# Re-timing the opening phase: DMA order, the step where the Fourier-table products are formed, transpose order of the input pieces, and a split parameter transpose

A Trainium2 kernel in Tile, reviewed for correctness before it was run.

## The reference

~~~python
import jax, jax.numpy as jnp
from jax import lax
import numpy as np
D_MODEL = 2048
BATCH = 1
SEQ = 512
DEPTH = 1
GRID_W = 64
CTX_LEN = 256
MIX_WIDTH = D_MODEL
FOURIER_WIDTH = MIX_WIDTH // 2
LRU_WIDTH = MIX_WIDTH - FOURIER_WIDTH
FOURIER_GROUPS = 4
FOURIER_GROUP_DIM = FOURIER_WIDTH // FOURIER_GROUPS
LRU_HEADS = 4
LRU_HEAD_DIM = LRU_WIDTH // LRU_HEADS
CONV_WIDTH = 4
CONV_LEFT = 2
LRU_C = 8.0
FFN_MULT = 256
D_FF = ((8 * D_MODEL + 3 * FFN_MULT - 1) // (3 * FFN_MULT)) * FFN_MULT
IN_COLS = FOURIER_WIDTH + 2 * LRU_WIDTH
N_MOD = 6
N_NORMS = 4
EPS = 1e-6
kernel_name = "hybrid_fourier_rglru_dit_block"
def rms_norm(x, g):
    xf = x.astype(jnp.float32)
    y = xf * lax.rsqrt(jnp.mean(xf * xf, axis=-1, keepdims=True) + EPS)
    return (y * g.astype(jnp.float32)).astype(x.dtype)
def modulate(h, shift, scale):
    return h * (1 + scale) + shift
def fourier_grid(u, w_four):
    bsz, length, _ = u.shape
    rows = length // GRID_W
    uf = u.astype(jnp.float32).reshape(bsz, rows, GRID_W, FOURIER_GROUPS, FOURIER_GROUP_DIM)
    z = jnp.fft.fftn(uf, axes=(1, 2, 4), norm="ortho").real
    z = z.reshape(bsz, length, FOURIER_GROUPS, FOURIER_GROUP_DIM).astype(u.dtype)
    return jnp.einsum("blgi,gij->blgj", z, w_four).reshape(bsz, length, FOURIER_WIDTH)
def fourier_seq(u, w_four):
    bsz, length, _ = u.shape
    uf = u.astype(jnp.float32).reshape(bsz, length, FOURIER_GROUPS, FOURIER_GROUP_DIM)
    z = jnp.fft.fftn(uf, axes=(1, 3), norm="ortho").real.astype(u.dtype)
    return jnp.einsum("blgi,gij->blgj", z, w_four).reshape(bsz, length, FOURIER_WIDTH)
def centred_depthwise_conv(u, w_conv, b_conv):
    length = u.shape[1]
    up = jnp.pad(u, ((0, 0), (CONV_LEFT, CONV_WIDTH - 1 - CONV_LEFT), (0, 0)))
    out = b_conv
    for k in range(CONV_WIDTH):
        out = out + w_conv[k] * up[:, k:k + length]
    return out
def rglru_coeffs(u, w_gates, b_gates, lam):
    bsz, length, _ = u.shape
    uh = u.reshape(bsz, length, LRU_HEADS, LRU_HEAD_DIM)
    gates = jnp.einsum("blhi,ghij->gblhj", uh, w_gates).reshape(2, bsz, length, LRU_WIDTH)
    gates = gates.astype(jnp.float32) + b_gates[:, None, None, :].astype(jnp.float32)
    r = jax.nn.sigmoid(gates[0])
    i = jax.nn.sigmoid(gates[1])
    log_a = -LRU_C * r * jax.nn.softplus(-lam.astype(jnp.float32))
    a = jnp.exp(log_a)
    x_in = jnp.sqrt(-jnp.expm1(2.0 * log_a)) * (i * u.astype(jnp.float32))
    return a, x_in
def _affine_combine(e1, e2):
    a1, b1 = e1
    a2, b2 = e2
    return a1 * a2, a2 * b1 + b2
def linear_scan(a, bx, h0):
    bx = bx.at[:, 0].add(a[:, 0] * h0)
    _, h = lax.associative_scan(_affine_combine, (a, bx), axis=1)
    return h
def mixing_sublayer(h_lat, h_ctx, w_in, w_four, conv_w, conv_b, lru_w, lru_b, lru_lam, w_out, with_ctx_out):
    split_at = (FOURIER_WIDTH, FOURIER_WIDTH + LRU_WIDTH)
    f_lat, r_lat, g_lat = jnp.split(h_lat @ w_in, split_at, axis=-1)
    f_ctx, r_ctx, g_ctx = jnp.split(h_ctx @ w_in, split_at, axis=-1)
    r_lat = centred_depthwise_conv(r_lat, conv_w, conv_b)
    r_ctx = centred_depthwise_conv(r_ctx, conv_w, conv_b)
    rec_lat, rec_ctx = [], []
    for d in range(2):
        a_c, b_c = rglru_coeffs(r_ctx, lru_w[d], lru_b[d], lru_lam[d])
        a_l, b_l = rglru_coeffs(r_lat, lru_w[d], lru_b[d], lru_lam[d])
        if d == 1:
            a_c, b_c, a_l, b_l = (jnp.flip(t, axis=1) for t in (a_c, b_c, a_l, b_l))
        h_c = linear_scan(a_c, b_c, jnp.zeros_like(a_c[:, 0]))
        h_l = linear_scan(a_l, b_l, h_c[:, -1])
        if d == 1:
            h_c, h_l = jnp.flip(h_c, axis=1), jnp.flip(h_l, axis=1)
        rec_lat.append(h_l)
        rec_ctx.append(h_c)
    rec_l = (rec_lat[0] + rec_lat[1]).astype(h_lat.dtype)
    y_lat = jnp.concatenate([fourier_grid(f_lat, w_four), jax.nn.gelu(g_lat) * rec_l], axis=-1) @ w_out
    if not with_ctx_out:
        return y_lat, None
    rec_c = (rec_ctx[0] + rec_ctx[1]).astype(h_ctx.dtype)
    y_ctx = jnp.concatenate([fourier_seq(f_ctx, w_four), jax.nn.gelu(g_ctx) * rec_c], axis=-1) @ w_out
    return y_lat, y_ctx
def swiglu(h, w_ffn_in, w_ffn_out):
    g, u = jnp.split(h @ w_ffn_in, 2, axis=-1)
    return (jax.nn.silu(g) * u) @ w_ffn_out
def setup_inputs(seed: int = 0) -> dict:
    key = jax.random.key(seed)
    ks = jax.random.split(key, 17)
    f32 = jnp.float32
    x = jax.random.normal(ks[0], (BATCH, SEQ, D_MODEL), f32)
    c = jax.random.normal(ks[1], (BATCH, D_MODEL), f32)
    ctx = jax.random.normal(ks[2], (BATCH, CTX_LEN, D_MODEL), f32)
    c_ctx = jax.random.normal(ks[3], (D_MODEL,), f32)
    w_ada = jax.random.normal(ks[4], (DEPTH, D_MODEL, N_MOD * D_MODEL), f32) * (0.5 * D_MODEL ** -0.5)
    b_ada = 0.02 * jax.random.normal(ks[5], (DEPTH, N_MOD * D_MODEL), f32)
    norm_g = 1.0 + 0.01 * jax.random.normal(ks[6], (DEPTH, N_NORMS, D_MODEL), f32)
    w_in = jax.random.normal(ks[7], (DEPTH, D_MODEL, IN_COLS), f32) * D_MODEL ** -0.5
    w_four = jax.random.normal(ks[8], (DEPTH, FOURIER_GROUPS, FOURIER_GROUP_DIM, FOURIER_GROUP_DIM), f32) * FOURIER_GROUP_DIM ** -0.5
    conv_w = jax.random.normal(ks[9], (DEPTH, CONV_WIDTH, LRU_WIDTH), f32) * CONV_WIDTH ** -0.5
    conv_b = 0.01 * jax.random.normal(ks[10], (DEPTH, LRU_WIDTH), f32)
    lru_w = jax.random.normal(ks[11], (DEPTH, 2, 2, LRU_HEADS, LRU_HEAD_DIM, LRU_HEAD_DIM), f32) * LRU_HEAD_DIM ** -0.5
    lru_b = 0.01 * jax.random.normal(ks[12], (DEPTH, 2, 2, LRU_WIDTH), f32)
    a_c = jax.random.uniform(ks[13], (DEPTH, 2, LRU_WIDTH), f32, minval=0.9, maxval=0.999)
    s = a_c ** (1.0 / LRU_C)
    lru_lam = jnp.log(s) - jnp.log1p(-s)
    w_out = jax.random.normal(ks[14], (DEPTH, MIX_WIDTH, D_MODEL), f32) * MIX_WIDTH ** -0.5
    w_ffn_in = jax.random.normal(ks[15], (DEPTH, D_MODEL, 2 * D_FF), f32) * D_MODEL ** -0.5
    w_ffn_out = jax.random.normal(ks[16], (DEPTH, D_FF, D_MODEL), f32) * D_FF ** -0.5
    return {"x": x, "c": c, "ctx": ctx, "c_ctx": c_ctx, "w_ada": w_ada, "b_ada": b_ada,
            "norm_g": norm_g, "w_in": w_in, "w_four": w_four, "conv_w": conv_w, "conv_b": conv_b,
            "lru_w": lru_w, "lru_b": lru_b, "lru_lam": lru_lam, "w_out": w_out,
            "w_ffn_in": w_ffn_in, "w_ffn_out": w_ffn_out}
def reference(x, c, ctx, c_ctx, w_ada, b_ada, norm_g, w_in, w_four, conv_w, conv_b,
              lru_w, lru_b, lru_lam, w_out, w_ffn_in, w_ffn_out):
    mod_lat = jnp.einsum("bd,ldm->lbm", jax.nn.silu(c), w_ada) + b_ada[:, None, :]
    mod_ctx = jnp.einsum("d,ldm->lm", jax.nn.silu(c_ctx), w_ada) + b_ada
    for layer in range(DEPTH):
        last = layer == DEPTH - 1
        ml = jnp.split(mod_lat[layer][:, None, :], N_MOD, axis=-1)
        mc = jnp.split(mod_ctx[layer][None, None, :], N_MOD, axis=-1)
        g = norm_g[layer]
        h_lat = modulate(rms_norm(x, g[0]), ml[0], ml[1])
        h_ctx = modulate(rms_norm(ctx, g[0]), mc[0], mc[1])
        y_lat, y_ctx = mixing_sublayer(h_lat, h_ctx, w_in[layer], w_four[layer], conv_w[layer], conv_b[layer],
                                       lru_w[layer], lru_b[layer], lru_lam[layer], w_out[layer],
                                       not last)
        x = x + ml[2] * rms_norm(y_lat, g[1])
        f_lat = swiglu(modulate(rms_norm(x, g[2]), ml[3], ml[4]), w_ffn_in[layer], w_ffn_out[layer])
        x = x + ml[5] * rms_norm(f_lat, g[3])
        if not last:
            ctx = ctx + mc[2] * rms_norm(y_ctx, g[1])
            f_ctx = swiglu(modulate(rms_norm(ctx, g[2]), mc[3], mc[4]), w_ffn_in[layer], w_ffn_out[layer])
            ctx = ctx + mc[5] * rms_norm(f_ctx, g[3])
    return x
_drawn_inputs = setup_inputs
def setup_inputs(seed=0):
    import zlib
    import numpy as np
    out = dict(_drawn_inputs(seed))
    spreads = {}
    factors = {'ctx': 2.811, 'norm_g': 8.0, 'conv_b': 5.586, 'lru_b': 31.847}
    for name, (base, spread) in spreads.items():
        noise = np.random.default_rng([zlib.crc32(name.encode()), seed]).standard_normal(out[name].shape)
        drawn = base * np.exp(spread * noise) if base else spread * noise
        out[name] = __import__('jax').numpy.asarray(drawn.astype(out[name].dtype))
    for name, factor in factors.items():
        out[name] = (out[name] * factor).astype(out[name].dtype)
    return out
~~~

## The kernel before

This version passed the check below.

Parts that the change does not touch are left out, as marked.

~~~python
import math
from collections import deque
from contextlib import ExitStack
import numpy as np
import concourse.bass as bass
import concourse.tile as tile
from concourse import mybir
from concourse._compat import with_exitstack
from concourse.masks import make_identity
F32 = mybir.dt.float32
F32R = mybir.dt.float32r
AF = mybir.ActivationFunctionType
OP = mybir.AluOpType
P = 128
D = 2048
KT = 16
SEQ = 512
CTX = 256
NE, NO = 258, 254
DFF = 5632
EPS = 1e-6
KN = {'p2k': 1, 'lord': 0, 'lag': 3, 'cws': 0, 'xo': 'xNcxxxcx..XX.X...C......X...C.C..C.X...X', 'xd': 3, 'order': 'xxsscxssxxxxxsssccc', 'TL': 3, 'TS': 7, 'Q7': 1.75, 'nA': 8, 'nB': 5, 'nX': 9, 'nO': 9, 'nE': 4, 'laA': 1, 'raA': 6, 'laB': 1, 'raB': 3, 'laO': 3, 'raO': 7, 'Q1': 3, 'Q2': 1.0, 'Q3': 0, 'Q4': 0, 'Q5': 3.0, 'Q6': 0.25, 'early': 3, 'tail': 'acb0de1f2', 'steps': 27, 'shift': 1, 'l1': 2000, 'vC': 0.1, 'pA': -100, 'vO': 0.0, 'fe2': 800, 'ap': -300, 't4': -300, 'gvO': -2000, 'sq': 2000, 'pO': 30, 'gvC': -2000, 'pX': -100, 'pC': -30, 'gvX': -30, 'xp': 300, 'pG': -800, 'p1': 100, 'tb': -30, 'gp': 2000, 'gvB': -30, 'vF': 0.25, 'hcp': -2000, 'mc': 800, 'rp': -800, 'vA': 0.25, 'gvF': -300, 'T2': 800, 'fs': 300, 'T5': -100, 'gvD': -100, 'op': -30, 'hp': 30, 'ni': 300, 'vB': 0.25, 'ysp': 300, 'T4': 800, 'gvR': 300, 'T1': -30, 'fi': 300, 'gvA': 800, 'T3': -800, 'pD': 800}
C_BADA, C_C, C_NG, C_CW, C_CB, C_LAM, C_LB, C_END = 0, 96, 128, 192, 224, 232, 248, 280
def _tables():
    j = np.arange(256)
    i = np.arange(128)
    ang = 2 * np.pi * ((j[:, None] * i[None, :]) % 256) / 256
    cc = np.concatenate([np.cos(ang), np.sin(ang)], axis=1)
    ext = np.zeros((256, 4, 128))
    for g in range(4):
        ext[:, g, g] = (-1.0) ** j
        ext[:, g, 4 + g] = (-1.0) ** j
    even = [(r, c) for r in (1, 2, 3) for c in range(64)] + [(r, c) for r in (0, 4) for c in range(33)]
    odd = [(r, c) for r in (1, 2, 3) for c in range(64)] + [(r, c) for r in (0, 4) for c in range(1, 32)]
    def phase(a):
        a = np.array(a)
        return 2 * np.pi * ((8 * a[:, None, 0] * a[None, :, 0] + a[:, None, 1] * a[None, :, 1]) % 64) / 64
    s = 1 / math.sqrt(SEQ * 256)
    wt = np.array([1.0 if (r in (0, 4) and c in (0, 32)) else 2.0 for r, c in even])
    cg = np.cos(phase(even)) * wt[:, None] * s
    sg = np.sin(phase(odd)) * 2 * s
    cg = cg.reshape(3, 86, NE).transpose(1, 0, 2)
    sgp = np.zeros((2, 128, NO))
    sgp[0] = sg[:128]
    sgp[1, :126] = sg[128:]
    sgp = sgp.transpose(1, 0, 2)
    f = lambda a: np.ascontiguousarray(a.astype(np.float32))
    return {"t_cc": f(cc), "t_ext": f(ext.reshape(256, 512)), "t_cg": f(cg.reshape(86, 3 * NE)),
            "t_sg": f(sgp.reshape(128, 2 * NO))}
class Load:
    def __init__(self):
        self.t = {"V": 0.0, "A": 0.0, "T": 0.0}
        self.last, self.even = None, True
class Eng:
    def __init__(self, eng, kind, load):
        self._e, self._k, self._l = eng, kind, load
    def __getattr__(self, name):
        fn = getattr(self._e, name)
        if name == "dma_start":
            return fn
        def call(out, *args, **kw):
            n = int(np.prod(out.shape[1:]))
            if self._k == "A":
                c = 225 + 0.833 * n + 93 * sum(hasattr(kw.get(x), "shape") for x in ("scale", "bias"))
            elif self._k == "V":
                c = 70 + (0.6 if name in ("tensor_copy", "tensor_scalar", "memset") else 1.13) * n
            else:
                c = max(0.4214 * n, 55.0)
            self._l.t[self._k] += c
            ins = fn(out, *args, **kw)
# ... lines 71 to 74 left out
class Stream:
# ... lines 76 to 88 left out
    def dma(self, upto):
        while self.nd < min(upto, self.lim):
            it = self.items[self.nd]
            it[2] = it[4]() if it[4] else self.alloc([1024], name="raw")
            for dst, src in it[0]:
                ins = it[3].dma_start(dst(it[2]), src)
                if it[4] and self.nu:
                    self.late(ins)
            self.nd += 1
    def prep(self, upto):
# ... lines 99 to 113 left out
def block_kernel(ctx, tc, a, out, dump=None):
    nc = tc.nc
    dump = dump or (lambda name, ap: None)
    cst = ctx.enter_context(tc.tile_pool(name="cst", bufs=1))
    pools = {}
    def open_pools(side, *specs):
        stack = ExitStack()
        for n, names in specs:
            first = names.split()[0]
            cnt[0] += 1
            po = stack.enter_context(tc.tile_pool(name=f"{first}_pool{cnt[0]}", bufs=n, side=side, reuse_waits="tile"))
# ... lines 125 to 127 left out
    RAW, WH = "raw gr", "wh wl fh fl"
    cnt = [0]
    ctx.enter_context(open_pools("left", (2, "ga al cpad j tt ws ext"),
                                 (18, "hh hlo xT Tn stg tb cw rows junk F thw tlw mz mxh mxl h2h h2l G y2")))
    sc = open_pools("left", (8, "x ch clo"))
    sp_ = open_pools("right", (KN["nA"], RAW), (16 - KN["nA"], WH), (6, "c cT"))
    pst = ExitStack()
    def psum(stack, name, n):
        return stack.enter_context(tc.tile_pool(name=name, bufs=n, space=bass.MemoryType.PSUM, reuse_waits="tile"))
    ps, ps2 = psum(pst, "psa", 3), psum(pst, "psh", 2)
    dr = ctx.enter_context(tc.tile_pool(name="dr", bufs=1, space=bass.MemoryType.DRAM))
    load = Load()
    V, A, T = Eng(nc.vector, "V", load), Eng(nc.scalar, "A", load), Eng(nc.tensor, "T", load)
    G = nc.gpsimd
    def st(shape, dt=F32, name="s"):
        cnt[0] += 1
        return pools[name].tile([P] + list(shape), dt, name=f"{name}{cnt[0]}", tag="s")
    def bank(name="b"):
        cnt[0] += 1
        return ps.tile([P, 1024], F32, name=f"{name}{cnt[0]}", tag="b")
    def half(name):
        cnt[0] += 1
        return ps2.tile([P, 512], F32, name=f"{name}{cnt[0]}", tag="h")
    def bank4(name="b"):
        return [bank(name), bank(name)]
    def b4(pair, i):
        return pair[i // 2][:, (i % 2) * 512:(i % 2 + 1) * 512]
# ... lines 155 to 190 left out
    def late(ins, last=None):
        tc.add_manual_dep(ins.ins, last or load.last, mybir.DependencyInfo(mybir.DependencyClass.NoSync, mybir.DependencyReason.DATA),
                          reason="not early")
    fill, owed = deque(), [0.0]
    def tick(n=0.0):
# ... lines 196 to 201 left out
    S = Stream(nc, st)
    S.pr, S.key, S.late = prq, "A", late
    act_d = dr.tile([KN["early"] * P, 1024], F32, name="act_d")
    ap_d = dr.tile([22 * P, 2 * 7 * 256], F32, name="ap_d")
    u_d = dr.tile([1024, 768], F32, name="u_d")
    rec_d = dr.tile([1024, SEQ], F32, name="rec_d")
    gelu_d = dr.tile([1024, SEQ], F32, name="gelu_d")
    x1_d = dr.tile([SEQ, D], F32, name="x1_d")
    cw_d = dr.tile([2 * P + 8, 1024], F32, name="cw_d")
    sil = cst.tile([P, 32], F32, name="sil")
# ... lines 212 to 215 left out
    def table_prep(n):
        def go(raw):
            hi = st([1024], F32R, "tb")
            if n == 0:
                lo = st([1024], F32R, "tb")
                split(raw[:, 0:512], hi[:, 0:512], lo[:, 0:512])
                return tuple(x[:, 0:512].rearrange("p (k c) -> p k c", k=2) for x in (hi, lo))
# ... lines 223 to 245 left out
    def first_steps():
        g = 0
        for s in range(72):
            yield s, range(g, 64) if s == 71 else range(g, max(g, min(64, s - 7 - KN["lag"])))
            g = max(g, min(64, s - 7 - KN["lag"]))
    for s, go in first_steps():
        if s == KN["cws"]:
            S.add([(lambda raw: raw[:, 0:512].rearrange("p (k c) -> p k c", k=2), a["t_cc"].rearrange("(k p) c -> p k c", p=P))],
                  table_prep(0))
# ... lines 255 to 280 left out
    LRU_STEPS = [min(32, max(0, n - KN["shift"]) * 32 // KN["steps"]) for n in range(33)]
# ... lines 282 to 293 left out
    OUT = [(2, k) for k in (4, 5, 6, 7, 0, 1, 2, 3)] + [(q, k) for q in (3, 0, 1, 0, 1) for k in range(8)]
    for qd, kq in OUT:
        wunit(wo, kq * 256, 2, qd * 512, 512)
    FCOL = {1: 0, 2: DFF}
    def ff_src(c, nm, i):
        r0, c0 = (int(nm[1]) - 1) * 1024 + i * 512, FCOL[int(nm[0])] + c * 256
        return a["w_ffn_in"][r0:r0 + 512, c0:c0 + 256].rearrange("(k p) c -> p k c", p=P)
    for c in range(KN["early"]):
        for nm in ("11", "12"):
            for i in range(2):
                S.add([(kv(4), ff_src(c, nm, i))], split_to((4, 256)))
    S.end()
    NS = 22
# ... lines 307 to 346 left out
    def t3(c):
# ... lines 348 to 350 left out
        return go
    def t4(c):
        def go(raw):
            r = w_split(raw)
            with prq("t4"):
                V.tensor_tensor(Tw[c], Tw[c], raw, op=OP.add)
            return r
# ... lines 358 to 365 left out
    for c in range(NS):
        S.add([(act_in(2), aps(c, 4, 6))], act_ops(2), None, lambda: st([1024], name="gr"))
        S.add([(whole, blk(1, 1, c))], t3(c))
        S.add([(whole, blk(2, 1, c))], t4(c))
    for c in range(NS):
        if c % 2 == 0:
# ... lines 372 to 375 left out
    def gload(i):
        if i < len(gmods) and i not in graw:
# ... lines 378 to 380 left out
            if S.key == "O":
                late(ins)
    def gstep(i):
        def go():
# ... lines 385 to 398 left out
    rows, m34 = {}, cst.tile([P, 3, KT], F32, name="m34")
    @prio("gr")
    def g_rows(m, h):
        g = rows[m, h] = st([1024], name="G")
        src = a["norm_g"][m - 1 if m == 2 else 3:m if m == 2 else 4, h * 1024:(h + 1) * 1024]
        late(G.dma_start(g, bass.AP(tensor=src.tensor, offset=src.offset, ap=[[0, P], [1, 1024]])))
        b, acc = bank("gr"), gacc.pop(h)
        for c in range(2):
            cs = slice(c * 512, (c + 1) * 512)
            T.matmul(b[:, cs], ones, acc[:, cs], start=True, stop=True)
        if m == 5 and h:
            V.scalar_tensor_tensor(g, b, -1.0, g, op0=OP.mult, op1=OP.mult)
        else:
            V.tensor_tensor(g, b, g, op=OP.mult)
    @prio("gr")
    def g_cols(m, h):
        b, acc = bank("gc"), gacc.pop(h)
        for j in range(8):
            T.matmul(b[:, 2 * j:2 * j + 2], acc[:, j * P:(j + 1) * P], ones[:, 0:2], start=j == 0, stop=j == 7, skip_group_check=True)
        V.tensor_copy(m34[:, m - 3, h * 8:(h + 1) * 8], b[:, 0:16].rearrange("p (j s) -> p j s", s=2)[:, :, 0])
    xt = [[st([1024], name="x") for _ in range(2)] for _ in range(4)]
    ct = [[st([1024], name="c") for _ in range(2)] for _ in range(2)]
    st1, st2, st3 = st([P], name="stg"), st([P], name="stg"), st([P], name="stg")
    sel = cst.tile([P, 2], F32, name="sel")
    c32 = st([KT, 32], name="cpad")
    for dst, src in ((st1[0:96, :], a["b_ada"]), (st1[96:112, :], a["c"]), (st1[112:128, :], a["c_ctx"]),
                     (st2[0:64, :], a["norm_g"]), (st2[64:96, :], a["conv_w"]), (st2[96:104, :], a["conv_b"]),
                     (st2[104:120, :], a["lru_lam"]), (st3[0:32, :], a["lru_b"])):
        A.dma_start(dst, src.rearrange("m (j p) -> (m j) p", p=P))
    S.lim = S.ends[0]
    cts = deque((t, h) for t in range(2) for h in range(2))
    xts = deque((t, h) for t in range(4) for h in range(2))
    for z in KN["order"]:
        if z == "s":
            S.dma(S.nd + 1)
        elif z == "c":
            t, h = cts.popleft()
            nc.sync.dma_start(ct[t][h], a["ctx"][t * P:(t + 1) * P, h * 1024:(h + 1) * 1024])
        else:
            t, h = xts.popleft()
            nc.sync.dma_start(xt[t][h], a["x"][t * P:(t + 1) * P, h * 1024:(h + 1) * 1024])
    S.phase()
    while cts:
        t, h = cts.popleft()
        nc.sync.dma_start(ct[t][h], a["ctx"][t * P:(t + 1) * P, h * 1024:(h + 1) * 1024])
    ident = cst.tile([P, P], F32, name="ident")
    make_identity(nc, ident)
    ones = cst.tile([P, P], F32, name="ones")
    G.memset(ones, 1.0)
    G.memset(c32, 0.0)
    cols = cst.tile([P, C_END], F32, name="cols")
    pb = bank("pb")
    T.transpose(pb[:, 0:128], st1, ident)
    T.transpose(pb[:, 128:248], st2[0:120, :], ident[0:120, 0:120])
    T.transpose(pb[:, 248:280], st3[0:32, :], ident[0:32, 0:32])
    V.tensor_copy(cols, pb[:, 0:C_END])
    A.activation(sil, cols[:, C_C:C_C + 32], AF.Silu)
    V.tensor_copy(c32[:, :, 0:2], sil.rearrange("p (s k) -> p k s", s=2))
    V.tensor_tensor(sel, ident[:, 0:2], ident[:, 32:34], op=OP.add)
    for g in (64, 96):
        V.tensor_tensor(sel, sel, ident[:, g:g + 2], op=OP.add)
    nstat = [0]
    def rstd_of(ss, n, scale=1.0):
        nstat[0] += 1
        t = cst.tile([P, 4 * n], F32, name=f"rs{nstat[0]}")
        ms, r, u, w = (t[:, i * n:(i + 1) * n] for i in range(4))
        V.tensor_scalar(ms, ss, 1.0 / D, EPS, op0=OP.mult, op1=OP.add)
        A.activation(u, ms, AF.Sqrt)
        V.reciprocal(r, u)
        V.tensor_tensor(w, r, r, op=OP.mult)
        V.tensor_tensor(w, w, ms, op=OP.mult)
        V.tensor_scalar(w, w, -0.5 * scale, 1.5 * scale, op0=OP.mult, op1=OP.add)
        V.tensor_tensor(r, r, w, op=OP.mult)
        return r
    ssp = cst.tile([P, 24], F32, name="ssp")
    junk = st([1024], name="junk")
    @prio("sq")
    def squares(tiles, col):
        n = len(tiles)
        for t in range(n):
            for h in range(2):
                A.activation(junk, tiles[t][h], AF.Square, accum_out=ssp[:, col + h * n + t:col + h * n + t + 1])
    @prio("ni")
    def norm_in(tiles, col, scale):
        n = len(tiles)
        ss = ssp[:, col + 2 * n:col + 3 * n]
        V.tensor_tensor(ss, ssp[:, col:col + n], ssp[:, col + n:col + 2 * n], op=OP.add)
        r = rstd_of(ss, n, scale)
        for t in range(n):
            V.tensor_scalar(tiles[t][0], tiles[t][0], r[:, t:t + 1], None, op0=OP.mult)
            A.activation(tiles[t][1], tiles[t][1], AF.Copy, scale=r[:, t:t + 1])
    squares(xt, 0)
    norm_in(xt, 0, 0.5)
    S.la, S.ra = KN["laA"], KN["raA"]
    @prio("cw")
    def cw_part(row, cs):
        sp = st([1024], name="cw")
        b = bank("cw")
        for pr in range(2):
            for k in range(2):
                r = tuple(x[:, 2 * pr:2 * pr + 2, :].rearrange("p g c -> p (g c)") for x in w4[k])
                mm3(b[:, pr * 512:(pr + 1) * 512], (cch[:, k, cs], ccl[:, k, cs]), r, k == 0, k == 1)
        V.tensor_copy(sp, b)
        G.dma_start(cw_d[row:row + P, :], sp)
    def cw_ext():
        sp = st([1024], name="cw")
        b = bank("cw")
        for g in range(4):
            for n, (k, x) in enumerate(((0, 0), (0, 1), (1, 0), (1, 1))):
# ... lines 508 to 519 left out
    def xT_bank(tiles, k, o):
        for t in range(len(tiles)):
            T.transpose(o[:, t * P:(t + 1) * P], tiles[t][k // 8][:, (k % 8) * P:(k % 8 + 1) * P], ident)
    def fold(Tn, dst):
        n = Tn.rearrange("p k (r c) -> p k r c", c=64)
# ... lines 525 to 537 left out
    tn = [None]
    @prio("xp")
    def x_piece(kp, ks=(0, 1)):
        if ks[0] == 0:
            tn[0] = st([2, 512], name="Tn")
            xT[kp] = st([2, 512], name="xT")
        b = bank("xb") if rb is None else half("xb")
        for n, k in enumerate(ks):
            xT_bank(xt, 2 * kp + k, b[:, n * 512:(n + 1) * 512])
# ... lines 547 to 550 left out
    def c_piece(kq, ks=(0, 1)):
        if ks[0] == 0:
            cT[kq] = st([4, 256], name="cT")
        b = bank("cb") if rb is None else half("cb")
        for n, k in enumerate(ks):
            for j in range(2):
                xT_bank(ct, 4 * kq + 2 * k + j, b[:, n * 512 + j * 256:n * 512 + (j + 1) * 256])
        A.copy(flat(cT[kq][:, 2 * ks[0]:2 * ks[-1] + 2, :]), b[:, 0:512 * len(ks)])
    mods = cst.tile([P, 4, KT], F32, name="mods")
    hl, hc = {}, {}
    @prio("mc")
    def mod_cols(cb, rows):
        b = half("mc")
        bv = b[:, 0:8].rearrange("p (m j s) -> p m j s", m=2, j=2)
        for m in range(2):
# ... lines 566 to 569 left out
        for s in range(2):
            V.tensor_tensor(mods[:, s, c4], bv[:, 0, :, s], cols[:, C_BADA + 2 * cb:C_BADA + 2 * cb + 2], op=OP.add)
            V.tensor_tensor(mods[:, 2 + s, c4], bv[:, 1, :, s], cols[:, C_BADA + 16 + 2 * cb:C_BADA + 18 + 2 * cb], op=OP.add)
            V.scalar_tensor_tensor(mods[:, 2 + s, c4], mods[:, 2 + s, c4], 1.0, cols[:, C_NG + 2 * cb:C_NG + 2 * cb + 2],
                                   op0=OP.add, op1=OP.mult)
    @prio("hp")
    def h_piece(kp):
        hi, lo = st([2, 512], F32R, "hh"), st([2, 512], F32R, "hlo")
# ... lines 578 to 586 left out
    hcs = [None]
    @prio("hcp")
    def hc_piece(cb):
        o = cb % 2 * 2
# ... lines 591 to 609 left out
    def xsteps():
        late, n = KN["xo"], {"x": 0, "c": 0}
        fn = {"x": x_piece, "c": c_piece}
        for z in late:
            if z == "N":
                squares(ct, 12)
# ... lines 616 to 623 left out
    hq = deque()
    def i_step(g):
        nonlocal rb, rc, wr
        if g == 0:
            rb, rc = bank4("r"), bank("rc")
        if g % 8 == 0:
            wr = S.use()
        in_kt(rb, rc, g // 4, wr, [g % 4])
    for s, go in first_steps():
        if s == KN["cws"]:
            cw_all()
        for g in go:
            i_step(g)
        cb, i = s // 8, s % 8
        if cb and i == 0:
            mod_cols(cb - 1, mr)
            hq.extend([lambda c=cb - 1: h_piece(c), lambda c=cb - 1: hc_piece(c)])
        elif hq:
            hq.popleft()()
        if s < 64:
            if i == 0:
                ab = half("ada")
            m, w = i // 4, S.use()
            for k in range(4):
                kt = i % 4 * 4 + k
                T.matmul(ab[32 * k:32 * k + 32, m * 256:(m + 1) * 256], c32[:, kt, :], w[:, k, :], start=kt < 4, stop=kt >= 12,
                         skip_group_check=True)
            if i == 7:
                mr = st([512], name="rows")
                A.copy(mr, ab)
        if s >= KN["xd"]:
            next(xq, None)
    sp_.close()
    sw = open_pools("right", (KN["nB"], RAW), (12 - KN["nB"], WH))
    sf = open_pools("right", (2, "fo"), (2, "gr cx"))
    sp_ = open_pools("right", (3, "ev"), (5, "rp u"))
    ext = st([4, 2, P], F32R, "ext")
    G.memset(f(ext), 0.0)
    ext_bufs.extend(ext[:, i] for i in range(4))
    S.la, S.ra, S.key = KN["laB"], KN["raB"], "B"
    S.phase()
    load.even = False
    lam = cols[:, C_LAM:C_LAM + 16]
    lt = cst.tile([P, 6, 16], F32, name="lt")
    mx, e, w, w2, acc, spc = (lt[:, i, :] for i in range(6))
    V.tensor_scalar(mx, lam, -1.0, 0.0, op0=OP.mult, op1=OP.max)
    V.scalar_tensor_tensor(e, mx, 2.0, lam, op0=OP.mult, op1=OP.add)
    A.activation(e, e, AF.Exp, scale=-1.0)
    V.tensor_scalar(w, e, 2.0, None, op0=OP.add)
    V.reciprocal(w, w)
    V.tensor_tensor(w, e, w, op=OP.mult)
    V.tensor_tensor(w2, w, w, op=OP.mult)
    V.tensor_scalar(acc, w2, 2.0 / 17, 2.0 / 15, op0=OP.mult, op1=OP.add)
    for n in range(6, -1, -1):
        V.tensor_tensor(acc, acc, w2, op=OP.mult)
        V.tensor_scalar(acc, acc, 2.0 / (2 * n + 1), None, op0=OP.add)
    V.tensor_tensor(acc, acc, w, op=OP.mult)
    V.tensor_tensor(acc, acc, mx, op=OP.add)
    V.tensor_scalar(spc, acc, -8.0, None, op0=OP.mult)
    def unfold(dst, E, O, neg=False):
        p, m = (OP.subtract, OP.add) if neg else (OP.add, OP.subtract)
        d3 = dst.rearrange("p (r c) -> p r c", c=64)
        E3 = E[:, 0:192].rearrange("p (r c) -> p r c", r=3)
        E04 = E[:, 192:258].rearrange("p (r c) -> p r c", r=2)
        O3 = O[:, 0:192].rearrange("p (r c) -> p r c", r=3)
        O04 = O[:, 192:254].rearrange("p (r c) -> p r c", r=2)
        V.tensor_tensor(d3[:, 1:4, :], E3, O3, op=p)
        V.tensor_tensor(d3[:, 7:4:-1, 63:0:-1], E3[:, :, 1:64], O3[:, :, 1:64], op=m)
        V.tensor_tensor(d3[:, 7:4:-1, 0], E3[:, :, 0], O3[:, :, 0], op=m)
        V.tensor_tensor(d3[:, 0:5:4, 1:32], E04[:, :, 1:32], O04, op=p)
        V.tensor_tensor(d3[:, 0:5:4, 63:32:-1], E04[:, :, 1:32], O04, op=m)
        V.tensor_copy(d3[:, 0:5:4, 0:33:32], E04[:, :, 0:33:32])
    @prio("rc")
    def raw_copy(pairs, extra=None):
        r = []
        for b in pairs + ([extra] if extra is not None else []):
            t = st([1024], name="ev")
            A.copy(t, b)
            r.append(t)
        return r
    @prio("rp")
    def r_piece(j, ev, evc):
        o = (j % 2) * 512
        rp = st([776], name="rp")
        G.memset(rp[:, 0:2], 0.0)
        G.memset(rp[:, 258:261], 0.0)
        G.memset(rp[:, 773:774], 0.0)
        unfold(rp[:, 261:773], ev[:, o:o + NE], ev[:, o + NE:o + 512])
        A.copy(rp[:, 2:258], evc[:, (j % 4) * 256:(j % 4 + 1) * 256])
        u = st([768], name="u")
        def conv():
            for o, b0, L in ((0, 0, CTX), (CTX, 259, SEQ)):
                d = u[:, o:o + L]
                cw = lambda k: cols[:, C_CW + k * 8 + j:C_CW + k * 8 + j + 1]
                A.activation(d, rp[:, b0:b0 + L], AF.Identity, bias=cols[:, C_CB + j:C_CB + j + 1], scale=cw(0))
                for k in range(1, 4):
                    V.scalar_tensor_tensor(d, rp[:, b0 + k:b0 + k + L], cw(k), d, op0=OP.mult, op1=OP.add)
            G.dma_start(u_d[j * P:(j + 1) * P, :], u)
        conv()
    @prio("gp")
    def g_piece(j, ev):
        gt = st([2, 512], name="gt")
# ... lines 726 to 740 left out
    fill.extend([gstep(i) for i in range(96)])
    rb, rc = bank4("r"), bank("rc")
    for kq in range(8):
        w = S.use()
        for k in range(2):
            in_kt(rb, rc, 2 * kq + k, w)
        tick(KN["Q1"])
    sp_.close()
    hc.clear()
    sc.close()
    sp_ = open_pools("left", (KN["nE"], "ev gt gl"), (21 - KN["nE"], "rp u us uh ul th q a2"))
    S.key = "G"
    r_done(1, rb, rc)
    sqrt_ins = []
    def lru():
        @prio("gu")
        def get_u(h):
            us, U = [], []
            for m in range(2):
                us.append(st([768], name="us"))
                late(G.dma_start(us[m], u_d[(2 * h + m) * P:(2 * h + m + 1) * P, :]))
            for m in range(2):
                U.append((st([768], F32R, "uh"), st([768], F32R, "ul")))
                split(us[m], *U[m])
            return us, U
        @prio("fi")
        def finish(h, rec):
            gl = st([2, 512], name="gl")
            late(G.dma_start(gl, gelu_d[2 * h * P:(2 * h + 2) * P, :].rearrange("(k p) c -> p k c", p=P)))
            for m in range(2):
                rc = rec[m][:, CTX:768]
# ... lines 772 to 800 left out
        for h in range(4):
            rec = {}
            for d in range(2):
                lr = []
                sp = lambda m: spc[:, d * 8 + 2 * h + m:d * 8 + 2 * h + m + 1]
                for m in range(2):
                    W = S.use()
                    bs = [bank("ga") for _ in range(2)]
                    for g in range(2):
                        for k in range(2):
# ... lines 811 to 813 left out
                    th = [st([768], name="th") for _ in range(2)]
                    with prq("l1"):
                        for g in range(2):
                            ci = C_LB + d * 16 + g * 8 + 2 * h + m
                            ins = A.activation(th[g], bs[g][:, 256:1024], AF.Sigmoid, bias=cols[:, ci:ci + 1])
                            if sqrt_ins and KN["lord"]:
                                late(ins, sqrt_ins[0])
                        V.tensor_tensor(th[1], th[1], us[m], op=OP.mult)
                    lr.append([m, th[0], th[1]])
# ... lines 823 to 836 left out
    L = lru()
# ... lines 838 to 840 left out
    for grp in range(2):
        gb = bank4("g")
        for kq in range(8):
            lru_step(8 * grp + kq)
            w = S.use()
            for k in range(2):
                in_kt(gb, None, 2 * kq + k, w)
            tick(KN["Q2"])
        g_done(grp, gb)
    F, mix, tables = [], {}, {}
# ... lines 851 to 855 left out
    TABLES = {"CX": (cw_d[2 * P:2 * P + 8, :], 1024, 8, ("cx", "cx")), "CW": (cw_d[0:P, :], 1024, P, ("thw", "tlw")),
              "SW": (cw_d[P:2 * P, :], 1024, P, ("thw", "tlw")), "CG": (a["t_cg"], 3 * NE, 86, ("th", "tl")),
              "SG": (a["t_sg"], 2 * NO, P, ("th", "tl"))}
    def table(name):
        src, n, parts, names = TABLES[name]
        raw = st([n], name="raw")
        late(G.dma_start(raw[0:parts, :], src))
        hi, lo = (st([n], F32R, x) for x in names)
        with prq("tb"):
            split(raw[0:parts, :], hi[0:parts, :], lo[0:parts, :])
        tables[name] = hi, lo
# ... lines 867 to 874 left out
    S.key = "F"
    fxb = bank("fx")[:, 0:512]
    for hf in range(2):
        fb = bank("f")
        for kq in range(8):
            lru_step(16 + 8 * hf + kq)
# ... lines 881 to 899 left out
            if hf and kq == 4:
                open_c()
            tick(KN["Q3"])
        if hf:
            Fx = st([2, 258], F32R, "F")
            with prq("fs"):
                split(fxb[0:8, 0:NE], Fx[0:8, 0, :], Fx[0:8, 1, :])
        for g in range(2):
            t = st([2, 512], F32R, "F")
            with prq("fs"):
                split(fb[:, g * 512:(g + 1) * 512], t[:, 0, :], t[:, 1, :])
            F.append(t)
# ... lines 912 to 915 left out
    CX, CW, SW, CG, SG = (tables[n] for n in ("CX", "CW", "SW", "CG", "SG"))
    for pr in range(2):
        Y = []
        for ot in range(3):
            b = bank("y")[:, 0:512]
            osl = slice(ot * 86, ot * 86 + 86)
            c2 = slice(pr * 512, pr * 512 + 512)
            mm3(b[0:86, :], (Fx[0:8, 0, osl], Fx[0:8, 1, osl]), (CX[0][0:8, c2], CX[1][0:8, c2]), True, False, late)
            for gg in range(2):
                g = 2 * pr + gg
                mm3(b[0:86, gg * 256:(gg + 1) * 256], (F[g][:, 0, osl], F[g][:, 1, osl]),
                    tuple(x[:, g * 256:(g + 1) * 256] for x in CW), False, gg == 1)
            t = st([2, 512], F32R, "Y1")
            with prq("ysp"):
                split(b[0:86, :], t[0:86, 0, :], t[0:86, 1, :])
            Y.append((t, 86))
        for ot, n in ((0, 128), (1, 126)):
            b = bank("y")[:, 0:512]
            osl = slice(NE + ot * 128, NE + ot * 128 + n)
            for gg in range(2):
                g = 2 * pr + gg
                mm3(b[0:n, gg * 256:(gg + 1) * 256], (F[g][:, 0, osl], F[g][:, 1, osl]),
                    tuple(x[:, g * 256:(g + 1) * 256] for x in SW), gg == 0, gg == 1, None if gg else late)
            t = st([2, 512], F32R, "Y2")
            with prq("ysp"):
                split(b[0:n, :], t[0:n, 0, :], t[0:n, 1, :])
            Y.append((t, n))
        for c in range(4 * pr, 4 * pr + 4):
            b = bank("z")[:, 0:512]
            cs = slice((c % 4) * P, (c % 4 + 1) * P)
            for ot, (t, n) in enumerate(Y):
# ... lines 947 to 957 left out
            dump(f"z{c}", zs[:, 0:512])
            tick(KN["Q4"])
            mix[c] = [(t[:, 0, i * P:(i + 1) * P], t[:, 1, i * P:(i + 1) * P]) for i in range(4)]
    del Y, CW, SW, CX, CG, SG, F, Fx, tables
# ... lines 962 to 971 left out
    ys = cst.tile([P, 4, 8], F32, name="ys")
# ... lines 973 to 977 left out
    for qd in (2, 3):
        obs[qd] = bank4("oq")
        for n, kq in enumerate((4, 5, 6, 7, 0, 1, 2, 3) if qd == 2 else range(8)):
            out_kts(lambda t: b4(obs[qd], t), 2 * kq, range(4), n == 0, n == 7)
            tick(KN["Q5"])
        for t in range(4):
            if qd == 2:
# ... lines 985 to 990 left out
    def p0(t):
        xr[t] = [st([1024], name="xr") for _ in range(2)]
        for h in range(2):
            late(G.dma_start(xr[t][h], a["x"][t * P:(t + 1) * P, h * 1024:(h + 1) * 1024]))
    @prio("p1")
    def p1(t):
        y[t][0] = st([1024], name="y")
        for q in range(2):
# ... lines 999 to 1015 left out
    def p2(th):
        x = [xr.pop(2 * th + t) for t in range(2)]
        for kq in range(4):
            b = bank("ht")
            hv[th, kq] = st([4, 256], name="hv")
            for t in range(2):
                for k in range(4):
                    kt = 4 * kq + k
                    T.transpose(b[:, k * 256 + t * P:k * 256 + (t + 1) * P], x[t][kt // 8][:, (kt % 8) * P:(kt % 8 + 1) * P], ident)
            for k in range(4):
                kt = 4 * kq + k
# ... lines 1027 to 1036 left out
    for th in range(2):
        ts = (2 * th, 2 * th + 1)
        if th == 1:
            for t in range(2):
                p0(t)
                p1(t)
        for q in range(2):
            obs[th, q] = bank("oq")
            for kq in range(8):
                out_kts(lambda t: obs[th, q][:, (t % 2) * 512:(t % 2 + 1) * 512], 2 * kq, ts, kq == 0, kq == 7)
                tick(KN["Q7"])
                if th and q and kq == KN["p2k"]:
                    p2(0)
        if th == 0:
# ... lines 1051 to 1055 left out
            G2 = [rows[2, h] for h in range(2)]
            V.scalar_tensor_tensor(m34[:, 2, :], m34[:, 1, :], 1.0, cols[:, C_NG + 32:C_NG + 48], op0=OP.add, op1=OP.mult)
            for t in range(4):
                V.tensor_tensor(y[t][1], y[t][1], G2[1], op=OP.mult)
# ... lines 1060 to 1066 left out
    XZ = {}
    @prio("fe")
    def ff_early(c):
        XZ[c] = bank("xz")
        for n, nm in enumerate(("11", "21")):
            ff_mm(XZ[c][:, n * 512:(n + 1) * 512], [S.use() for _ in range(2)], nm, True)
    for kq in range(4):
        operand(("11", "21")[kq // 2], kq % 2, hv[0, kq], "h2h")
    STEPS = {"a": lambda: p0(2), "b": lambda: p1(2), "c": lambda: p0(3), "d": lambda: p1(3), "e": lambda: None, "f": lambda: p2(1),
             "0": lambda: ff_early(0), "1": lambda: ff_early(1), "2": lambda: ff_early(2)}
    for x in KN["tail"]:
        STEPS[x]()
    sp_.close()
    ctx.enter_context(open_pools("left", (10, "hq xr2")))
    tt = [st([4, 256], name="tt") for _ in range(2)]
    with prq("T1"):
        for i in range(2):
            V.tensor_tensor(tt[i], hv[1, i], hv[0, i], op=OP.subtract)
            operand("T1", i, tt[i], "h2h")
    with prq("T2"):
        for i in range(2):
            V.tensor_tensor(tt[i], hv[1, 2 + i], tt[i], op=OP.subtract)
            operand("T2", i, tt[i], "hq")
    with prq("T5"):
        for i in range(2):
            operand("22", i, hv[1, 2 + i], "h2h")
    with prq("T3"):
        for i in range(2):
            V.tensor_tensor(hv[1, i], hv[1, 2 + i], hv[1, i], op=OP.subtract)
            operand("T3", i, hv[1, i], "hq")
    with prq("T4"):
        for i in range(2):
            V.tensor_tensor(tt[i], hv[0, 2 + i], tt[i], op=OP.subtract)
            operand("T4", i, tt[i], ("h2h", "hq")[i])
    sh.close()
    sw.close()
    sp_ = open_pools("right", (8, "fe"), (KN["nX"], "wr"), (19 - KN["nX"], "wh"))
    S.key = "X"
    PHASES = (("11", "11", "X"), ("S1", "T1", "Y"), ("S2", "T2", "X"), ("S4", "22", "Y"), ("S3", "T3", "X"), ("12", "21", "Z"),
              ("22", "T4", "X"))
    ffw = {}
    def ff_load(c, nm):
# ... lines 1109 to 1113 left out
    def ff_prep(c, op):
        w = ffw
        ff_load(c, {"11": ("11",), "S1": ("21", "22"), "S4": ("12",)}.get(op, ()))
        if c < KN["early"] and op in ("11", "12"):
            return None
        if op == "S1":
# ... lines 1120 to 1129 left out
        return r
    @prio("ap")
    def act_store(c, e1, e2):
        dst = ap_d[c * P:(c + 1) * P, :].rearrange("p (h n c) -> p h n c", h=2, n=7)
# ... lines 1134 to 1145 left out
    LATER = {5 + 3 * n: n for n in range(KN["early"])}
# ... lines 1147 to 1153 left out
    while seq or ready:
        c, (wn, hn, po), W = ff_use()
        if po == "Y" and wn == "S1":
            fy = bank("fy")
            Y = fy[:, 0:512]
        if wn == "11" and c >= KN["early"]:
            XZ[c] = bank("xz")
        X, Z = XZ[c][:, 0:512], (XZ[c] if c < KN["early"] else fy)[:, 512:1024]
        if W:
# ... lines 1163 to 1187 left out
        else:
            V.tensor_tensor(e1, X, e1, op=OP.mult)
            if c < KN["early"]:
                G.dma_start(act_d[c * P:(c + 1) * P, 0:512], e1)
                G.dma_start(act_d[c * P:(c + 1) * P, 512:1024], e2)
# ... lines 1193 to 1196 left out
    sp_.close()
    ctx.enter_context(open_pools("right", (4, "gr"), (KN["nX"], "raw"), (19 - KN["nX"], WH)))
    S.la, S.ra, S.key = KN["laO"], KN["raO"], "O"
    S.phase()
    X, Y = ([bank(n) for _ in range(2)] for n in ("fX", "fY"))
# ... lines 1202 to 1214 left out
    def take(name, src, po):
        with prq("fe2"):
            e[name] = copies(src, po)
    def run(joint, new, mid, end, q):
# ... lines 1219 to 1230 left out
    def mid3():
        with prq("fe2"):
            for t in range(2):
                V.tensor_tensor(e[2][t], e[2][t], Y[t], op=OP.add)
    def end3():
        with prq("fe2"):
            for t in range(2):
                V.tensor_tensor(e[5][t], e[5][t], X[t], op=OP.add)
# ... lines 1239 to 1242 left out
    def xres(t):
        for h in range(2):
            xr[t, h] = st([1024], name="xr2")
            late(nc.sync.dma_start(xr[t, h], x1_d[t * P:(t + 1) * P, h * 1024:(h + 1) * 1024]))
    def store(t, h, c0, c1, r, eng):
        V.scalar_tensor_tensor(y[t][h][:, c0:c1], y[t][h][:, c0:c1], r, xr[t, h][:, c0:c1], op0=OP.mult, op1=OP.add)
# ... lines 1249 to 1271 left out
    TAIL = KN["TL"]
# ... lines 1273 to 1303 left out
_SHAPES = {"x": (512, 2048), "c": (1, 2048), "ctx": (256, 2048), "c_ctx": (1, 2048), "w_ada": (2048, 12288),
# ... lines 1305 to 1307 left out
def kernel(**inputs):
# ... lines 1309 to 1313 left out
    aps = {n: nc.dram_tensor(f"in_{n}", v.shape, F32, kind="ExternalInput").ap() for n, v in arrays.items()}
    out = nc.dram_tensor("out", (SEQ, D), F32, kind="ExternalOutput").ap()
# ... lines 1316 to 1320 left out
~~~

## The change

The change aims to start the adaLN matmuls sooner. The eight tiles of x are loaded first, then modulation weights ahead of the context tiles, and the products of the DFT tables with w_four move from step 0 to step 32 of the opening loop. The packed parameter columns are transposed in two parts, so that SiLU of the conditioning vectors waits only for its own staging tile. The RG-LRU lambda preparation is also pinned by `late`, so that the scheduler does not pull it into the opening phase.

~~~diff
--- before.py
+++ after.py
@@ -18,9 +18,9 @@
 CTX = 256
 NE, NO = 258, 254
 DFF = 5632
 EPS = 1e-6
-KN = {'p2k': 1, 'lord': 0, 'lag': 3, 'cws': 0, 'xo': 'xNcxxxcx..XX.X...C......X...C.C..C.X...X', 'xd': 3, 'order': 'xxsscxssxxxxxsssccc', 'TL': 3, 'TS': 7, 'Q7': 1.75, 'nA': 8, 'nB': 5, 'nX': 9, 'nO': 9, 'nE': 4, 'laA': 1, 'raA': 6, 'laB': 1, 'raB': 3, 'laO': 3, 'raO': 7, 'Q1': 3, 'Q2': 1.0, 'Q3': 0, 'Q4': 0, 'Q5': 3.0, 'Q6': 0.25, 'early': 3, 'tail': 'acb0de1f2', 'steps': 27, 'shift': 1, 'l1': 2000, 'vC': 0.1, 'pA': -100, 'vO': 0.0, 'fe2': 800, 'ap': -300, 't4': -300, 'gvO': -2000, 'sq': 2000, 'pO': 30, 'gvC': -2000, 'pX': -100, 'pC': -30, 'gvX': -30, 'xp': 300, 'pG': -800, 'p1': 100, 'tb': -30, 'gp': 2000, 'gvB': -30, 'vF': 0.25, 'hcp': -2000, 'mc': 800, 'rp': -800, 'vA': 0.25, 'gvF': -300, 'T2': 800, 'fs': 300, 'T5': -100, 'gvD': -100, 'op': -30, 'hp': 30, 'ni': 300, 'vB': 0.25, 'ysp': 300, 'T4': 800, 'gvR': 300, 'T1': -30, 'fi': 300, 'gvA': 800, 'T3': -800, 'pD': 800}
+KN = {'p2k': 1, 'lord': 0, 'lag': 3, 'cws': 32, 'xo': 'xxxxNcxc..XX.X...C......X...C.C..C.X...X', 'xd': 2, 'order': 'xxxxxxxxssssccccssss', 'TL': 3, 'TS': 7, 'Q7': 1.75, 'nA': 8, 'nB': 5, 'nX': 9, 'nO': 9, 'nE': 4, 'laA': 1, 'raA': 6, 'laB': 1, 'raB': 3, 'laO': 3, 'raO': 7, 'Q1': 3, 'Q2': 1.0, 'Q3': 0, 'Q4': 0, 'Q5': 3.0, 'Q6': 0.25, 'early': 3, 'tail': 'acb0de1f2', 'steps': 27, 'shift': 1, 'l1': 2000, 'vC': 0.1, 'pA': -100, 'vO': 0.0, 'fe2': 800, 'ap': -300, 't4': -300, 'gvO': -2000, 'sq': 2000, 'pO': 30, 'gvC': -2000, 'pX': -100, 'pC': -30, 'gvX': -30, 'xp': 300, 'pG': -800, 'p1': 100, 'tb': -30, 'gp': 2000, 'gvB': -30, 'vF': 0.25, 'hcp': -2000, 'mc': 800, 'rp': -800, 'vA': 0.25, 'gvF': -300, 'T2': 800, 'fs': 300, 'T5': -100, 'gvD': -100, 'op': -30, 'hp': 30, 'ni': 300, 'vB': 0.25, 'ysp': 300, 'T4': 800, 'gvR': 300, 'T1': -30, 'fi': 300, 'gvA': 800, 'T3': -800, 'pD': 800}
 C_BADA, C_C, C_NG, C_CW, C_CB, C_LAM, C_LB, C_END = 0, 96, 128, 192, 224, 232, 248, 280
 def _tables():
     j = np.arange(256)
     i = np.arange(128)
@@ -448,13 +448,15 @@
     G.memset(c32, 0.0)
     cols = cst.tile([P, C_END], F32, name="cols")
     pb = bank("pb")
     T.transpose(pb[:, 0:128], st1, ident)
-    T.transpose(pb[:, 128:248], st2[0:120, :], ident[0:120, 0:120])
-    T.transpose(pb[:, 248:280], st3[0:32, :], ident[0:32, 0:32])
-    V.tensor_copy(cols, pb[:, 0:C_END])
+    V.tensor_copy(cols[:, 0:128], pb[:, 0:128])
     A.activation(sil, cols[:, C_C:C_C + 32], AF.Silu)
     V.tensor_copy(c32[:, :, 0:2], sil.rearrange("p (s k) -> p k s", s=2))
+    pb2 = bank("pb")
+    T.transpose(pb2[:, 128:248], st2[0:120, :], ident[0:120, 0:120])
+    T.transpose(pb2[:, 248:280], st3[0:32, :], ident[0:32, 0:32])
+    V.tensor_copy(cols[:, 128:C_END], pb2[:, 128:C_END])
     V.tensor_tensor(sel, ident[:, 0:2], ident[:, 32:34], op=OP.add)
     for g in (64, 96):
         V.tensor_tensor(sel, sel, ident[:, g:g + 2], op=OP.add)
     nstat = [0]
@@ -665,9 +667,9 @@
     load.even = False
     lam = cols[:, C_LAM:C_LAM + 16]
     lt = cst.tile([P, 6, 16], F32, name="lt")
     mx, e, w, w2, acc, spc = (lt[:, i, :] for i in range(6))
-    V.tensor_scalar(mx, lam, -1.0, 0.0, op0=OP.mult, op1=OP.max)
+    late(V.tensor_scalar(mx, lam, -1.0, 0.0, op0=OP.mult, op1=OP.max))
     V.scalar_tensor_tensor(e, mx, 2.0, lam, op0=OP.mult, op1=OP.add)
     A.activation(e, e, AF.Exp, scale=-1.0)
     V.tensor_scalar(w, e, 2.0, None, op0=OP.add)
     V.reciprocal(w, w)
~~~

## The check

The check is the build for the chip, then a run in the instruction-level simulator with its race detector on. The run must end, and the outputs must be finite and agree with the reference within bounds. The ways it can end:

A. it passes
B. a data race: two accesses to the same memory (SBUF, PSUM or DRAM) that nothing orders, a PSUM bank conflict among them
C. a semaphore race: a wait that different increments can meet, or an increment or clear that is not ordered with a wait and can change what the wait sees
D. deadlock or hang: instructions wait on each other for ever, whether the build finds the cycle, the simulator stops, or the run times out
E. NaN or inf turns up in an output or on the way
F. wrong values: finite, but they differ from the reference by more than the check allows
G. a read of memory that was never written or still holds another tile's data, or an access out of bounds
H. the build refuses the kernel: no space, an operand or instruction that the hardware rules do not allow, or a check of the builder such as low-precision accumulation
I. the chip stops the program with an error

## The review, before the run

**PSUM in the opening loop (highest risk).** `ps` holds three tiles of tag "b", each [P, 1024] F32, and `ps2` holds two halves. Together these take all eight banks.

`i_step` at g == 0 runs `rb, rc = bank4("r"), bank("rc")`, which is 2 + 1 = 3 tiles and so the whole of `ps`. With `lag` 3, `first_steps` yields g = 0 when `s - 10` reaches 1, at s = 11. Accumulation over kt 0..15 ends with g = 63 at s = 71, so the three tiles can be released only when the `r` results are read out after the loop. `x_piece` and `c_piece` allow for this with `bank("xb") if rb is None else half("xb")`.

`cw_part` does not. It always takes `b = bank("cw")`, and so does `cw_ext`. With `cws` 0 these ran at s = 0, before `rb` existed. With `cws` 32 they run after 21 accumulation steps, with no "b" slot free. The cw matmuls must therefore wait for all 64 `i_step`s.

**Can the remaining `i_step`s go ahead first?** They need `hl[6]` to `hl[15]`, from `h_piece(3)` to `h_piece(7)`. `h_piece(c)` runs at s = 8(c+1)+1, so only c = 0, 1, 2 precede step 32 and `h_piece(3)` is at s = 33. Its `hh` and `hlo` tiles come from the 18-slot pool, which also serves `tb` and `cw` under the one tag "s".

- By order: the first write of the `cw` tile is `V.tensor_copy(sp, b)`, and it precedes the `hh` write of `h_piece(3)`. That copy waits for b, b waits for rb/rc, rb/rc wait for `hl[6]`, and `hl[6]` waits for its turn behind `sp`. This is a cycle.
- By count, ignoring order: the `hh`/`hlo` pairs are reused by the later g and f projections, so all 16 stay live. The cw work takes six more tiles of that pool: three `tb` tiles that the cw matmuls hold (hi and lo of the DFT table, plus hi alone of `t_ext`) and three `cw` tiles. 16 + 6 = 22 exceeds 18, and so does 16 + 3 = 19 without the `cw` tiles, so the pool would also be short if these tiles were live at the same time.

Reordering other ready work cannot free a "b" tile. The slot allocator should report this at build time.

**Stream order.** The producer adds the tables at the top of the body when `s == KN["cws"]`, and the consumer calls `cw_all()` at the same place. At s = 32 the only g is 21, which takes no new unit. The order matches.

**`xo` and `xd`.** Both strings have five x, two c and one N in the first eight places, with the same tail. With `xd` 2 these run at s = 2..9, before rb is set at 11, so the two-bank pieces are legal. N still precedes the first c. `c_piece(0)` at s = 7 precedes `hc_piece(0)` at s = 10. The last X moves to s = 41, ahead of `hc_piece(4)` at 42, so the x slots are released in time.

**`order`.** It has eight x, four c and eight s. Eight raw tiles fit `nA` = 8.

**Split of `cols`.** `pb` columns 0:128 feed `cols[:, 0:128]`, and `C_C` is 96..127, so SiLU reads written data. `pb2` columns 128:280 are all written by the two transposes before the copy of `128:C_END`. Two "b" tiles fit three slots at that point. Both parts land where the single copy put them.

**`late` on the lambda op.** It adds only an ordering edge from `load.last`. The line that sets `load.last` is left out. If it recorded Vector instructions too, the edge could point at itself; this stays open, and it would also be a cycle.

**Numerics and races.** No arithmetic changes. The `cw_d` write still precedes its reads in the `table` function.

Least trust: `b = bank("cw")`, reached at step 32 while rb and rc own all of `ps`.

A 6%, B 1%, C 1%, D 86%, E 0.5%, F 1.5%, G 1%, H 2.5%, I 0.5%.

Forecast: D.

## The result

The version deadlocked.

~~~text
DeadlockException: Deadlock detected!
Tile ga249_1724 (needed by I-1725, InstMemset from kernel.py::391) is waiting for a slot of tag 's' of pool 'ga_pool1' (bufs=2); all of that tag's slots are held by cpad22_109, ext225_1532.
Tile cw140_829 (needed by I-830, InstMatmult from kernel.py::70) is waiting for a slot of tag 'b' of pool 'psa' (bufs=3); all of that tag's slots are held by r73_426, r74_427, rc75_428.
Tile raw178_1102 (needed by I-1103, InstDMACopy from kernel.py::94) is waiting for a slot of tag 's' of pool 'raw_pool4' (bufs=8); all of that tag's slots are held by raw155_945, raw156_951, raw157_959, raw160_989, raw164_1009, raw165_1021, raw169_1047, raw172_1067.
If the tiles on a line above must be live at the same time, raise bufs= for their tag or give some of them another tag.
  line 1318, in kernel: with tile.TileContext(nc, schedule_with_timeline_sim=True) as tc:
~~~

## The repair

A later version passed the same check. Against the failing version:

~~~diff
--- before.py
+++ after.py
@@ -13,19 +13,19 @@
 OP = mybir.AluOpType
 P = 128
 D = 2048
 KT = 16
 SEQ = 512
 CTX = 256
 NE, NO = 258, 254
 DFF = 5632
 EPS = 1e-6
-KN = {'p2k': 1, 'lord': 0, 'lag': 3, 'cws': 32, 'xo': 'xxxxNcxc..XX.X...C......X...C.C..C.X...X', 'xd': 2, 'order': 'xxxxxxxxssssccccssss', 'TL': 3, 'TS': 7, 'Q7': 1.75, 'nA': 8, 'nB': 5, 'nX': 9, 'nO': 9, 'nE': 4, 'laA': 1, 'raA': 6, 'laB': 1, 'raB': 3, 'laO': 3, 'raO': 7, 'Q1': 3, 'Q2': 1.0, 'Q3': 0, 'Q4': 0, 'Q5': 3.0, 'Q6': 0.25, 'early': 3, 'tail': 'acb0de1f2', 'steps': 27, 'shift': 1, 'l1': 2000, 'vC': 0.1, 'pA': -100, 'vO': 0.0, 'fe2': 800, 'ap': -300, 't4': -300, 'gvO': -2000, 'sq': 2000, 'pO': 30, 'gvC': -2000, 'pX': -100, 'pC': -30, 'gvX': -30, 'xp': 300, 'pG': -800, 'p1': 100, 'tb': -30, 'gp': 2000, 'gvB': -30, 'vF': 0.25, 'hcp': -2000, 'mc': 800, 'rp': -800, 'vA': 0.25, 'gvF': -300, 'T2': 800, 'fs': 300, 'T5': -100, 'gvD': -100, 'op': -30, 'hp': 30, 'ni': 300, 'vB': 0.25, 'ysp': 300, 'T4': 800, 'gvR': 300, 'T1': -30, 'fi': 300, 'gvA': 800, 'T3': -800, 'pD': 800}
+KN = {'p2k': 1, 'lord': 0, 'lag': 3, 'cws': 9, 'xo': 'xxxxNcxc..XX.X...C......X...C.C..C.X...X', 'xd': 2, 'order': 'xxxxxxxxssssccccssss', 'TL': 3, 'TS': 7, 'Q7': 1.75, 'nA': 8, 'nB': 5, 'nX': 9, 'nO': 9, 'nE': 4, 'laA': 1, 'raA': 6, 'laB': 1, 'raB': 3, 'laO': 3, 'raO': 7, 'Q1': 3, 'Q2': 1.0, 'Q3': 0, 'Q4': 0, 'Q5': 3.0, 'Q6': 0.25, 'early': 3, 'tail': 'acb0de1f2', 'steps': 27, 'shift': 1, 'l1': 2000, 'vC': 0.1, 'pA': -100, 'vO': 0.0, 'fe2': 800, 'ap': -300, 't4': -300, 'gvO': -2000, 'sq': 2000, 'pO': 30, 'gvC': -2000, 'pX': -100, 'pC': -30, 'gvX': -30, 'xp': 300, 'pG': -800, 'p1': 100, 'tb': -30, 'gp': 2000, 'gvB': -30, 'vF': 0.25, 'hcp': -2000, 'mc': 800, 'rp': -800, 'vA': 0.25, 'gvF': -300, 'T2': 800, 'fs': 300, 'T5': -100, 'gvD': -100, 'op': -30, 'hp': 30, 'ni': 300, 'vB': 0.25, 'ysp': 300, 'T4': 800, 'gvR': 300, 'T1': -30, 'fi': 300, 'gvA': 800, 'T3': -800, 'pD': 800}
 C_BADA, C_C, C_NG, C_CW, C_CB, C_LAM, C_LB, C_END = 0, 96, 128, 192, 224, 232, 248, 280
 def _tables():
     j = np.arange(256)
     i = np.arange(128)
     ang = 2 * np.pi * ((j[:, None] * i[None, :]) % 256) / 256
     cc = np.concatenate([np.cos(ang), np.sin(ang)], axis=1)
     ext = np.zeros((256, 4, 128))
     for g in range(4):
         ext[:, g, g] = (-1.0) ** j
~~~

## Why

**The fault.** `cws` moved from 0 to 32. `cw_part` always takes a PSUM tile of tag "b" (`b = bank("cw")`), and at step 32 that tag has no free slot.

The names made by `st`, `bank` and `half` share one counter, `cnt`, so their numbers give code order.

1. **Holders first.** `first_steps` yields g = 0 at s = 11, where `rb, rc = bank4("r"), bank("rc")` makes r73, r74 and rc75. They fill all three slots of `psa`. They accumulate over kt 0..15, which is g = 0..63, up to s = 71.
2. **Waiter later.** At s = 32 `cw_all()` runs before `i_step(21)` and asks for cw140. It is the first "b" tile after rc75, because `x_piece` and `c_piece` use `half(...)` once `rb` is set. The tool prints it: `all of that tag's slots are held by r73_426, r74_427, rc75_428`.
3. **What the holders need.** kt 6 begins at g = 24 (s = 35) and reads `hl[6]`, which `h_piece(3)` makes. `h_piece(3)` is queued at s = 32 and popped at s = 33, after `cw_all()` in code.
4. **The closing edge.** `hh`, `hlo` and the SBUF tile `sp = st([1024], name="cw")` share one tag in the 18-slot pool, and tiles of a tag are first written in code order. The first write of `sp` is `V.tensor_copy(sp, b)`, which needs cw140. So cw140 waits for the r tiles, the r tiles wait for `hl[6]`, `hl[6]` waits behind `sp`, and `sp` waits for cw140.

No line of the message names the 18-slot pool. That fits step 4: its next writer lacks data, not a slot.

**The other two lines are consequences.** `mr = st([512], name="rows")` uses the same tag, so `A.copy(mr, ab)` at s = 39 is also behind `sp`. `mod_cols(4)` then has no input, and by this trace the ada matmuls stop at s = 40.

- **raw178:** the holders raw155 to raw172 come before it in code and after cw140. They wait for consumers that no longer run. Which of them feed ada and which feed `w_in` is not settled, since the stream's preparation lines are left out.
- **ga249:** its holder cpad22 is `c32`, made before the loop and read by ada matmuls up to s = 63. The other holder, ext225, comes after the loop and before ga249.

**The repair.** Only `cws` changes, to 9. `cw_all()` then comes two steps before r and rc exist, so the cw banks are granted first, and their copies need only the products of the DFT tables with `w_four`. At s = 9 it also precedes `h_piece(0)`, and nothing that `sp` needs waits on an `hh` tile. The cycle is removed, not hidden.

Everything else in the failing change is still in the passing version: `xo`, `xd`, `order`, the two-part `cols` transpose, and `late(...)` on the lambda op. None of it is the fault.

By code order, `cws` 10 or 11 would also place `cw_all()` before r, because it runs ahead of the `go` loop; any later value up to 65 leaves an `h_piece` behind `sp`. Neither is run.

Raising `bufs` for `psa`, as the tool suggests, has no room. A [P, 1024] F32 tile is two banks, so 3 × 2 plus two `half` tiles of one bank each uses all eight banks listed on the Trainium skill's page "PSUM — Partial Sum Buffer".

## On a chip

The chip never meets this fault, because the build stops inside the `TileContext` and no program is produced. Within Tile it is a real cycle, made of storage, data and the rule that tiles of one tag are first written in code order: no issue order that keeps that rule satisfies it. The run does not settle whether an allocation that let `hh` overtake `sp` could finish. This rests on the code and the tool message.

## The review in hindsight

The review was right in letter and mechanism. The deciding step was to set the trip at which `rb, rc` take the whole of `ps` (s = 11) against the trip at which `b = bank("cw")` is now reached (s = 32). It then asked whether the accumulation could finish without the cw tiles. The "by order" bullet, which puts `V.tensor_copy(sp, b)` ahead of the `hh` write of `h_piece(3)`, gives the closing edge.

The second arm, "16 + 6 = 22 exceeds 18", is neither confirmed nor refuted by the run. The order edge stops the 18-slot pool first, so the message names no waiter on it. The count also rests partly on lines left out, such as the body of `in_kt` and part of the table preparation.

The doubt left open, that the edge from `late` on the lambda op "could point at itself", is closed by the repaired version, which keeps that line and passes.

## What to carry to other kernels

When a knob moves a block of work to another loop trip, list the tags it allocates from and find which long-lived accumulators hold those slots at the new trip. Then ask whether those accumulators can finish without anything that comes after the moved block in code. A shared tag can close the cycle with slots to spare, because its tiles are first written in code order. Among several waiting tiles in a deadlock report, the one earliest in code is the first to trace; here the other two followed from it.
